# A change to a kernel

A Trainium2 kernel in Tile. Each change is traced through the code before it is run; then its result is given, and at the end why.

## The inputs

From the reference program:

~~~python
D_MODEL = 1024
BATCH = 1
SEQ = 1024
DEPTH = 1
DEC_BATCH = 8
DEC_SEQ = 1
PAST_LEN = 8192
PAGE_SIZE = 128
EXPAND = 2
D_INNER = EXPAND * D_MODEL
HEAD_DIM = 64
N_HEADS = D_INNER // HEAD_DIM
N_GROUPS = 8
HEADS_PER_GROUP = N_HEADS // N_GROUPS
D_STATE = 128
CONV_WIDTH = 4
CONV_DIM = D_INNER + 2 * N_GROUPS * D_STATE
CHUNK = 128
POOL_DIM = D_MODEL
POOL_WINDOWS = (2, 4, 8, 16)
N_POOL_GROUPS = len(POOL_WINDOWS)
POOL_GROUP_DIM = POOL_DIM // N_POOL_GROUPS
POOL_BUF = max(POOL_WINDOWS) - 1
D_FF = -(-8 * D_MODEL // (3 * 256)) * 256
IN_WIDTHS = (D_INNER, CONV_DIM, N_HEADS, POOL_DIM, D_MODEL, D_MODEL)
IN_DIM = sum(IN_WIDTHS)
EPS = 1e-6
kernel_name = 'hybrid_ssd_pool_gated_decoder_step'
_drawn_inputs = setup_inputs
def setup_inputs(seed: int = 0) -> dict:
    key = jax.random.key(seed)
    ks = jax.random.split(key, 24)
    f32 = jnp.float32
    nrm = lambda k, s, sc: jax.random.normal(k, s, f32) * sc
    gain = lambda k, n: 1.0 + nrm(k, (DEPTH, n), 0.05)
    dt0 = jnp.exp(jax.random.uniform(ks[10], (DEPTH, N_HEADS), f32, np.log(1e-3), np.log(1e-1)))
    return {
        'x_prompt': nrm(ks[0], (BATCH, SEQ, D_MODEL), 1.0),
        'x_sample': nrm(ks[1], (DEC_BATCH, DEC_SEQ, D_MODEL), 1.0),
        'state_conv': nrm(ks[2], (DEPTH, DEC_BATCH, CONV_WIDTH - 1, CONV_DIM), 1.0),
        'state_ssm': nrm(ks[3], (DEPTH, DEC_BATCH, N_HEADS, HEAD_DIM, D_STATE), 0.1),
        'state_pool': nrm(ks[4], (DEPTH, DEC_BATCH, POOL_BUF, POOL_DIM), 1.0),
        'norm_mix_pre': gain(ks[5], D_MODEL),
        'norm_mix_post': gain(ks[6], D_MODEL),
        'norm_ffn_pre': gain(ks[7], D_MODEL),
        'norm_ffn_post': gain(ks[8], D_MODEL),
        'w_in': nrm(ks[9], (DEPTH, D_MODEL, IN_DIM), D_MODEL ** -0.5),
        'conv_w': nrm(ks[11], (DEPTH, CONV_WIDTH, CONV_DIM), CONV_WIDTH ** -0.5),
        'conv_b': nrm(ks[12], (DEPTH, CONV_DIM), 0.01),
        'dt_bias': dt0 + jnp.log(-jnp.expm1(-dt0)),
        'a_log': jnp.log(jax.random.uniform(ks[13], (DEPTH, N_HEADS), f32, 1.0, 16.0)),
        'd_skip': 1.0 + nrm(ks[14], (DEPTH, N_HEADS), 0.1),
        'ssm_norm': gain(ks[15], D_INNER),
        'w_pool_group': nrm(ks[16], (DEPTH, N_POOL_GROUPS, POOL_GROUP_DIM, POOL_GROUP_DIM), POOL_GROUP_DIM ** -0.5),
        'pool_scale': 1.0 + nrm(ks[17], (DEPTH, POOL_DIM), 0.1),
        'w_branch_a': nrm(ks[18], (DEPTH, D_INNER, D_MODEL), D_INNER ** -0.5),
        'w_branch_b': nrm(ks[19], (DEPTH, POOL_DIM, D_MODEL), POOL_DIM ** -0.5),
        'w_out': nrm(ks[20], (DEPTH, D_MODEL, D_MODEL), D_MODEL ** -0.5),
        'w_ffn_in': nrm(ks[21], (DEPTH, D_MODEL, 2 * D_FF), D_MODEL ** -0.5),
        'w_ffn_out': nrm(ks[22], (DEPTH, D_FF, D_MODEL), D_FF ** -0.5),
    }
def setup_inputs(seed=0):
    import zlib
    import numpy as np
    out = dict(_drawn_inputs(seed))
    spreads = {}
    factors = {'conv_b': 3.791}
    for name, (base, spread) in spreads.items():
        noise = np.random.default_rng([zlib.crc32(name.encode()), seed]).standard_normal(out[name].shape)
        drawn = base * np.exp(spread * noise) if base else spread * noise
        out[name] = __import__('jax').numpy.asarray(drawn.astype(out[name].dtype))
    for name, factor in factors.items():
        out[name] = (out[name] * factor).astype(out[name].dtype)
    return out
~~~

## The kernel

This version passes the check below. Parts that the changes do not touch are left out, as marked.

~~~python
from contextlib import ExitStack
import concourse.bass as bass
import concourse.tile as tile
from concourse import mybir
from concourse.masks import make_identity
from concourse._compat import with_exitstack
F32 = mybir.dt.float32
F32R = mybir.dt.float32r
AF = mybir.ActivationFunctionType
ALU = mybir.AluOpType
AX = mybir.AxisListType
PSUM = bass.MemoryType.PSUM
DRAM = bass.MemoryType.DRAM
P = 128
SEQ = 1024
NS = 8
T = SEQ + NS
W = T // 3
KT = 8
TH = [slice(i * W, (i + 1) * W) for i in range(3)]
G = 8
# ... lines 22 to 24 left out
UW = 1060
CW = 1056
# ... lines 27 to 30 left out
LTH = (slice(0, 384), slice(384, 768), slice(768, T))
LTOK = (0, 128, 136)
NR = 36
WOUT = [(tuple(range(8)), (4, 5, 6, 7)), ((7, 6, 5, 4, 0, 1, 2, 3), ())]
Q = T // 4
QS = [slice(i * Q, (i + 1) * Q) for i in range(4)]
TOKQ = (0, 128, 130)
FILL = 4
UNITS = [u for i in range(FILL, NFF) for u in [(i, (0, 1))] + [(i - FILL, (1,))] * (i < 2 * FILL)]
PRODS = (("pj", "B11"), ("Sy", "B21"), ("pj", "T2"), ("T", "T1"), ("Sy", "B22"), ("pj", "T3"), ("pj", "T4"))
AHEAD = 4
PN0 = (1, 2, 3, 4, 5, 6, 8, 8, 10, 11, 11, 11)
PN1 = (0, 1, 4, 6, 6, 8, 9, 11, 13, 14)
XE = ((0, 0, 1, 1, 0, 0, 1, 1), (0, 0, 1, 1, 1, 0, 1, 1))
XA = ((1, 1, 1, 1), (0, 1, 1, 1))
FFE = (0, 0, 0, 0, 0, 0, 0, 0)
WSQ = (0, 1, 0, 0)
MIDS = (4, 6, 7)
# ... lines 49 to 59 stand in the diff
PP_GSSM, PP_PSC, PP_CB, PP_CW, PP_D = 32, 48, 56, 88, 216
NPP = 232
WZ, WX, WB, WC, WU, WGA, WGB = 0, 16, 32, 40, 48, 56, 64
def schedule(main, side, at, extra=(), run=None):
    for n, _ in enumerate(main):
        for i, m in enumerate(extra):
            if m == n:
                run(i)
        for _ in range(at.count(n)):
            next(side, None)
# ... lines 70 to 77 stand in the diff
    if side is not None:
# ... lines 79 to 85 stand in the diff
    sync, act, dve, pool, pe = nc.sync, nc.scalar, nc.vector, nc.gpsimd, nc.tensor
    const = ctx.enter_context(tc.tile_pool(name="const", bufs=1))
    rp = ctx.enter_context(tc.tile_pool(name="rp", bufs=NR))
    wp = ctx.enter_context(tc.tile_pool(name="wp", bufs=2))
    dram = ctx.enter_context(tc.tile_pool(name="scr", bufs=1, space=DRAM))
    ps_ctx = ExitStack()
    ps = [ps_ctx.enter_context(tc.tile_pool(name="ps", bufs=2, space=PSUM))]
    xp_ctx = ExitStack()
    xp = xp_ctx.enter_context(tc.tile_pool(name="xp", bufs=4))
    def row(n=T, dt=F32, name="row"):
        return rp.tile([P, n], dt, name=name, tag="R")
    def bank(tag):
        return ps[0].tile([P, 512], F32, name=tag, tag=tag, bufs={"pj": 4, "T": 2, "S": 1, "y": 1}[tag])
    def dbank():
        return ps[0].tile([P, 1024], F32, name="dj", tag="dj", bufs=3)
# ... lines 101 to 107 stand in the diff
        for blk in range(4):
            want(("in", WU + blk), wi[WU + blk], eng=pool if blk == 1 else dve)
        want(("pool", 0), wpool[0], 512)
        for n, name in enumerate(PAIRS):
            for i in range(2):
# ... lines 113 to 129 stand in the diff
                    want(("wo", i, ob), wo[ob], eng=pool if i else dve, rows_=ob in kept)
        for j in range(FILL):
            for i in range(2):
                want(("ff", j, i), wfi[j, i], eng=dve if FFE[2 * j + i] else pool)
        for j, _ in UNITS:
            for i in range(2):
                want(("fr", j, i), wfi[j, i], raw="big" if i else "wr")
        for s in range(len(SLICES)):
            for i in range(2 if s == 0 else 4):
                want(("fo", s, i), wff[i] if s == 0 else wfo[s - 1, i], rows_=s == len(SLICES) - 1)
    stage = {"raw": [], "split": {}, "nd": 0, "ns": 0, "nu": 0}
    def w_dma():
        i = stage["nd"]
        if i < len(plan):
            _, src, n, _, _, kind = plan[i]
            if kind == "big":
                raw = big(n, "wu")
            elif kind == "xp":
                raw = xp.tile([P, T], F32, name="wu", tag="x")[:, :n]
            else:
                raw = wp.tile([P, n], F32, name="wr", tag="wr", bufs=2)
            sync.dma_start(out=raw, in_=src)
            stage["raw"].append(raw)
            stage["nd"] += 1
    def w_split():
        i = stage["ns"]
        if i < len(plan) and plan[i][5] is None:
            _, _, n, eng, rows_, _ = plan[i]
            raw = stage["raw"].pop(0)
            if rows_:
                wh, wl = row(n, F32R, "wh"), row(n, F32R, "wl")
            else:
                wh = wp.tile([P, n], F32R, name="wh", tag="wh", bufs=2)
                wl = wp.tile([P, n], F32R, name="wl", tag="wl", bufs=2)
# ... lines 164 to 168 left out
    def load_w(*key):
        i = stage["nu"]
        assert plan[i][0] == key, (plan[i][0], key)
        if stage["ns"] <= i:
            w_split()
        stage["nu"] += 1
        w_split()
        return stage["split"].pop(i)
# ... lines 177 to 216 left out
    def pcol(base, i):
        return ppt[:, base + i:base + i + 1]
    def mm3(out, wh, wl, xh, xl, start, stop):
        pe.matmul(out, wh, xh, start=start, stop=False)
        pe.matmul(out, wh, xl, start=False, stop=False)
        return pe.matmul(out, wl, xh, start=False, stop=stop)
    def sum_cols(bk, src, toks=TOK, c0=0):
        for i, off in enumerate(toks):
            pe.matmul(bk[:, c0 + i:c0 + i + 1], src[:, off:off + P], ones[:, 0:1], start=True, stop=True)
    def rstd_diag(bk, scale, epst, n=3):
# ... lines 227 to 242 left out
    def rstd_spread(dgs, toks=TOK, fence=None):
        ob = bank("T")
        for i, off in enumerate(toks):
            lo = toks[1] + P - off if i == 2 else 0
# ... lines 247 to 252 left out
    xh = [None] * KT
    xl = [None] * KT
# ... lines 255 to 268 left out
    def in_scale(th, rB):
        los = []
        sl = TH[th]
        for k in range(KT):
# ... lines 273 to 278 left out
            hi = act.copy(out=xh[k][:, sl], in_=x_rows[k][:, sl])
            lo = dve.tensor_tensor(out=xl[k][:, sl], in0=x_rows[k][:, sl], in1=xh[k][:, sl], op=ALU.subtract)
# ... lines 281 to 284 left out
    def in_units(wts, th, mids=()):
        pts = [bank("pj")[:, :W] for _ in wts]
        for k in range(KT):
            bs = slice(k * P, (k + 1) * P)
# ... lines 289 to 294 left out
    def in_unit(wt, th):
        return in_units([wt], th)[0]
    def load_in(blk):
        return load_w("in", blk)
    s_yb = dram.tile([KT, P, T], F32, name="s_yb")
# ... lines 300 to 302 left out
    def pool_proj(gi, first=False):
        us = [row(UW, name="U") for _ in range(2)]
        for U in us:
# ... lines 306 to 310 left out
        def evac(kb, th, pt):
            act.copy(out=us[kb][:, 16 + th * W:16 + (th + 1) * W], in_=pt)
        if first:
# ... lines 314 to 318 left out
            hi = in_scale(0, rB)
            with tc.issue_after(hi):
                ws.append(load_in(WU + 2 * gi + 1))
            for th in range(3):
# ... lines 323 to 325 left out
                pts = in_units(ws, th, {} if th == 2 else {MIDS[0]: lambda: dg.extend(in_rstd(nxt[th])),
# ... lines 327 to 336 left out
    def pool_group(gi, us):
        w = 2 << gi
        ds = []
        for kb in range(2):
            blk = 2 * gi + kb
            U = us[kb]
# ... lines 343 to 352 left out
            while st < w:
                lo = 16 - (w - 2 * st)
# ... lines 355 to 380 left out
    def pool_mix(gi, dh, dl, wts=None):
        wh, wl = wts or load_w("pool", gi)
        for ob in range(2):
            blk = 2 * gi + ob
            yb = row(name="yb")
            for th in range(3):
                pt = dbank() if gi else bank("pj")
                for k in range(2):
                    bs = slice(k * 256 + ob * P, k * 256 + ob * P + P)
# ... lines 390 to 409 left out
        pt = bank(("y", "S", "y")[th])
# ... lines 411 to 415 left out
        return act.copy(out=d4[:, TH[th]], in_=pt[:, :W]).ins
    def dt_phase(cp):
        pd = bank("T")
        for c in range(9):
            cs = slice(c * P, (c + 1) * P) if c < 8 else slice(T - P, T)
            pe.matmul(pd[:, c * 32:(c + 1) * 32], d4[:, cs], id4, start=True, stop=True)
        x3 = row(288, name="dx")
# ... lines 423 to 447 left out
    def dt_phase2(an):
# ... lines 449 to 451 left out
        b1 = bank("T")
        pe.matmul(b1[:, 0:256], tri, dta[:, 0:256], start=True, stop=True)
        pe.matmul(b1[:, 256:512], stri, dta[:, 0:256], start=True, stop=True)
        b2 = bank("T")
        pe.matmul(b2[:, 0:256], ones, dta[:, 0:256], start=True, stop=True)
        acf = acT.rearrange("p c h -> p (c h)")
        act.copy(out=acf, in_=b1[:, 0:256])
# ... lines 459 to 462 left out
        b3 = bank("T")
        pe.transpose(b3[:, 0:P], acf[:, 0:P], ident)
        pe.transpose(b3[:, P:2 * P], acf[:, P:2 * P], ident)
        ar = row(256, name="ar")
        dve.tensor_copy(out=ar, in_=b3[:, 0:256])
        sync.dma_start(out=s_ac.rearrange("(a c) h i -> (c h) a i", a=2), in_=ar.rearrange("p (a i) -> p a i", a=2))
        ea = row(256, name="ea")
        act.activation(out=ea, in_=b3[:, 0:256], func=AF.Exp)
# ... lines 471 to 477 left out
        b4 = bank("T")
        for q_ in range(2):
            for r2 in range(2):
                i = q_ * 2 + r2
                pe.transpose(b4[:16, i * P:(i + 1) * P], dsc[:, q_, r2, :], ident)
        dr = row(32, name="dr")
        drv = dr[:16].rearrange("p (i b) -> p i b", i=4)
        dve.tensor_copy(out=drv, in_=b4[:16].rearrange("p (i t) -> p i t", i=4)[:, :, P - NS:])
        sync.dma_start(out=s_dt.rearrange("q r (h b) -> h (q r) b", b=NS), in_=drv)
# ... lines 487 to 493 stand in the diff
    def t_sums():
        for k in range(4):
            eng = pool if k % 2 else dve
            a, b, c, d = (x_rows[i][:, sl] for i in (k, 4 + k) for sl in (lo_, hi_))
            eng.tensor_tensor(out=d, in0=d, in1=b, op=ALU.subtract)
            eng.tensor_tensor(out=b, in0=b, in1=a, op=ALU.subtract)
            eng.tensor_tensor(out=a, in0=a, in1=d, op=ALU.add)
            eng.tensor_tensor(out=c, in0=c, in1=a, op=ALU.subtract)
    def t_split():
        for k in range(4):
            if k % 2 == 0:
                t2.append((row(dt=F32R, name="t2h"), row(dt=F32R, name="t2l")))
            h, l = (r_[:, k % 2 * H:k % 2 * H + H] for r_ in t2[k // 2])
            act.copy(out=h, in_=x_rows[k][:, lo_])
            dve.tensor_tensor(out=l, in0=x_rows[k][:, lo_], in1=h, op=ALU.subtract)
        for k in range(4):
            h, l = row(dt=F32R, name="t43h"), row(dt=F32R, name="t43l")
            act.copy(out=h, in_=x_rows[4 + k])
            dve.tensor_tensor(out=l, in0=x_rows[4 + k], in1=h, op=ALU.subtract)
# ... lines 513 to 529 stand in the diff
        if name in ("T3", "T4"):
            return tuple(r_[:, hi_ if name == "T3" else lo_] for r_ in t43[k])
# ... lines 532 to 537 stand in the diff
    ring1 = []
    raw1 = {}
    def prep1(i):
        name, pi = items1[i]
        a_, b_ = slice(0, 512), slice(512, 1024)
        if name == "m":
            raw1["m"] = (load_raw("pr", "m", pi),) * 3
        elif pi == 0:
            g_, u_ = load_raw("pr", name, 0), load_raw("pr", name, 1)
            s_ = xp.tile([P, T], F32, name="ws", tag="x")
            raw1[name] = (g_, u_, s_)
            pool.tensor_tensor(out=s_[:, a_], in0=u_[:, a_], in1=u_[:, b_], op=ALU.add)
            pool.tensor_tensor(out=s_[:, b_], in0=s_[:, a_], in1=g_[:, a_], op=ALU.subtract)
        g_, u_, s_ = raw1[name]
        s_ = s_[:, :1024] if name != "m" else s_
        if name == "m":
            del raw1[name]
        elif pi == 1:
            pool.tensor_tensor(out=u_[:, a_], in0=g_[:, a_], in1=u_[:, a_], op=ALU.subtract)
        elif pi == 2:
            pool.tensor_tensor(out=s_[:, b_], in0=g_[:, b_], in1=s_[:, b_], op=ALU.subtract)
        elif pi == 6:
            del raw1[name]
        src = g_[:, a_] if name == "m" else (g_, s_, g_, u_, s_, u_, s_)[pi][:, (a_, b_, b_, a_, a_, b_, b_)[pi]]
        n_ = ("wh", "wl")[i % 2]
        w = wp.tile([P, 1024], F32R, name=n_, tag=n_, bufs=2)
        act.copy(out=w[:, a_], in_=src)
        dve.tensor_tensor(out=w[:, b_], in0=src, in1=w[:, a_], op=ALU.subtract)
        ring1.append(w)
# ... lines 567 to 573 stand in the diff
                pool.memset(r_[:, 0:o], 0.0)
        else:
            o = 0
            rs = [row(name="Z" if name[0] == "z" else "gt") for _ in range(2)]
        return rs, [r_[:, o + t * H:o + t * H + H] for r_ in rs for t in range(2)]
    pair = {}
    items1 = []
    for n, name in enumerate(PAIRS):
        items1 += [(name, pi) for pi in range(7)]
        if n in MIXES:
            items1.append(("m", MIXES[n]))
    def product1(i):
        name, pi = items1[i]
        if name == "m":
            w = ring1.pop(0)
            gi, hl = pend.pop(0)
# ... lines 590 to 592 left out
        if pi == 0:
            pair["rows"], pair["q"] = pair_rows(name)
        q11, q12, q21, q22 = (two_(q_) for q_ in pair["q"])
        w = ring1.pop(0)
        if pi in (0, 1, 3, 4):
            pair[pi] = dbank()
        pt = pair[{2: 0, 5: 3, 6: 4}.get(pi, pi)]
        first = pi in (0, 1, 3, 4)
        for b_ in range(2):
            cs = slice(b_ * Q, b_ * Q + Q)
            o = pt[:, b_ * 512:b_ * 512 + Q]
            for k in range(4):
                h, l = operand1(PROD1[pi], k)
                wh_, wl_ = w[:, k * P:(k + 1) * P], w[:, 512 + k * P:512 + (k + 1) * P]
                pe.matmul(o, wh_, h[:, cs], start=first and k == 0, stop=False, skip_group_check=True)
                pe.matmul(o, wh_, l[:, cs], start=False, stop=False, skip_group_check=True)
                pe.matmul(o, wl_, h[:, cs], start=False, stop=k == 3, skip_group_check=True)
        v = pt.rearrange("p (b c) -> p b c", b=2)[:, :, :Q]
        if pi == 0:
            act.copy(out=q22, in_=v)
        elif pi == 1:
            dve.tensor_tensor(out=q12, in0=q22, in1=v, op=ALU.add)
        elif pi == 2:
            act.copy(out=q11, in_=v)
        elif pi == 3:
            dve.tensor_tensor(out=q22, in0=q12, in1=v, op=ALU.add)
        elif pi == 4:
            dve.tensor_tensor(out=q22, in0=q22, in1=v, op=ALU.add)
        elif pi == 5:
            dve.tensor_tensor(out=q21, in0=q12, in1=v, op=ALU.add)
        else:
            dve.tensor_tensor(out=q12, in0=q12, in1=v, op=ALU.add)
    def conv(U, S, cb):
        def tap(k):
            i = 32 + cb * 4 + k
            return hcw[:, i:i + 1]
# ... lines 629 to 635 stand in the diff
    def finish_pair(name, rs):
        kind = name.rstrip("0123456789")
# ... lines 638 to 648 stand in the diff
                pool.tensor_copy(out=spots(U)[:, :, 0:3], in_=pv_[:, j])
                pool.tensor_copy(out=spots(U)[:, :, 3], in_=nw[:, j])
# ... lines 651 to 664 stand in the diff
        else:
            for j in (1, 0):
                act.activation(out=rs[j], in_=rs[j], func=AF.Tanh, scale=0.5)
                sync.dma_start(out=(s_ga if kind == "ga" else s_gb)[2 * n + j], in_=rs[j])
                yield
    dt_setup()
    us = pool_proj(0, True)
    cp = dt_mm(2)
    t_sums()
    t_split()
    us1 = pool_proj(1)
    t1_split()
    pool_mix(0, *pool_split(pool_group(0, us)))
    an = dt_phase(cp)
    ps_ctx.close()
    ps_ctx = ExitStack()
    ps[0] = ps_ctx.enter_context(tc.tile_pool(name="ps1", bufs=2, space=PSUM))
    x_rows.clear()
# ... lines 683 to 710 stand in the diff
    rBs = ssacc
    srd = [None]
    def ssm_rms(th, step):
        if step == 0:
            bk = bank("T")
            sum_cols(bk, ssacc[:, TH[th]])
            srd[0] = rstd_diag(bk, 1.0 / 2048, eps4)
# ... lines 718 to 779 stand in the diff
        return S[:, SOFF:SOFF + 32].rearrange("p (b k) -> p b k", k=4)[:, :, 0]
    def ssd(g):
        d = grp[g]
        SB, SC, SX = d["B"], d["C"], (d["x0"], d["x1"])
        tb = bank("T")
        bcs = sp.tile([P, 2, NS], F32, name="bcs", tag="bcs", bufs=1)
        for i, S in enumerate((SB, SC)):
            pool.tensor_copy(out=bcs[:, i], in_=samples(S))
        pe.transpose(tb[:16, 0:P], bcs.rearrange("p a b -> p (a b)"), ident)
        bcr = sp.tile([16, P], F32, name="bcr", tag="bcr", bufs=1)
        act.copy(out=bcr, in_=tb[:16, 0:P])
        sync.dma_start(out=s_bc[g].rearrange("a (b n) -> (a b) n", n=P), in_=bcr)
        Y = [row(name="Y") for _ in range(2)]
        hs = slice(4 * g, 4 * g + 4)
# ... lines 794 to 796 left out
        def stage1(c):
            cs = slice(c * P, (c + 1) * P)
            tb = bank("T")
            pe.transpose(tb[:, 0:P], SB[:, cs], ident)
            pe.transpose(tb[:, P:2 * P], SX[0][:, cs], ident)
# ... lines 802 to 827 left out
        def stage2(c, BT, xdt, wx, eA, E):
# ... lines 829 to 852 left out
            if c % 2 == 1:
                for a in range(2):
# ... lines 855 to 857 left out
                    c2 = 1 if c == 1 else 0
# ... lines 859 to 861 left out
        bc = []
        dst = {}
        def v3(t):
            return t.rearrange("p (b n) -> p b n", n=P)
        def decode(a, step):
            hp = 2 * g + a
            if step == 0:
# ... lines 869 to 875 left out
                dve.tensor_tensor(out=dx, in0=samples(SX[a]), in1=dts[:, 0, hp * 8:hp * 8 + 8], op=ALU.mult)
                tmp = row(1024, name="tmp") if a == 0 else bc[0]
                pool.tensor_tensor(out=v3(tmp), in0=v3(bc[0]), in1=b4x(dx, P), op=ALU.mult)
                dve.tensor_tensor(out=v3(st), in0=v3(st), in1=b4x(dts[:, 1, hp * 8:hp * 8 + 8], P), op=ALU.mult)
                dst[a] = (st, tmp)
            elif step == 1:
                st, tmp = dst[a]
                dve.tensor_tensor(out=st, in0=st, in1=tmp, op=ALU.add)
                sync.dma_start(out=o_ssms[hp], in_=v3(st))
                pool.tensor_tensor(out=tmp, in0=st, in1=bc[1], op=ALU.mult)
            else:
                st, tmp = dst.pop(a)
                ys = sp.tile([P, NS], F32, name="ys", tag="ys", bufs=1)
                dve.reduce_sum(out=ys, in_=v3(tmp), axis=AX.X)
                dve.scalar_tensor_tensor(out=Y[a][:, SEQ:T], in0=samples(SX[a]), scalar=pcol(PP_D, hp), in1=ys,
                                         op0=ALU.mult, op1=ALU.add)
        st1 = {}
        for u in range(2 * NCH + 2):
            if u % 2 == 0 and u < 2 * NCH:
                st1[u // 2] = stage1(u // 2)
            if u >= 3 and u % 2 == 1:
                c = (u - 3) // 2
# ... lines 898 to 904 stand in the diff
            if u < 2 * NCH + 1:
                yield
        sync.dma_start(out=o_ssmp[g], in_=hst[0].rearrange("p r q -> p (r q)"))
        for a in range(2):
            blk = 2 * g + a
            dve.tensor_tensor(out=Y[a], in0=Y[a], in1=d[f"z{a}"], op=ALU.mult)
            sync.dma_start(out=s_y[blk], in_=Y[a])
            if blk == 0:
                act.activation(out=ssacc, in_=Y[a], func=AF.Square)
            else:
                q = row(name="q")
                act.activation(out=q, in_=Y[a], func=AF.Square)
# ... lines 917 to 1012 stand in the diff
    xr = {}
    keep = {}
    H2 = 2 * Q
    def chunk(c):
        return slice(c * H2, (c + 1) * H2)
    def load_xr(c):
        xr[c] = []
        for i in range(4):
            r_ = row(name="xr")
            sync.dma_start(out=r_.rearrange("p (o t) -> p o t", o=2), in_=xT[:, 2 * i:2 * i + 2, chunk(c)])
            xr[c].append(r_)
    def sq_add(src, sl, first, eng=pool):
        if first:
            act.activation(out=sacc[:, sl], in_=src, func=AF.Square)
        else:
            q = big(sl.stop - sl.start, "sq")
            act.activation(out=q, in_=src, func=AF.Square)
            eng.tensor_tensor(out=sacc[:, sl], in0=sacc[:, sl], in1=q, op=ALU.add)
    def sum_diag(c):
        bk = bank("T")
        for p in range(2):
            sum_cols(bk, sacc[:, QS[2 * c + p]], TOKQ, 3 * p)
# ... lines 1035 to 1037 left out
    def wout_pass(c):
        order, kept = WOUT[c]
        for i, ob in enumerate(order):
            wh, wl = keep.pop(ob) if ob in keep else load_w("wo", c, ob)
# ... lines 1042 to 1045 left out
            dst = mo[c][ob // 2][:, ob % 2 * H2:ob % 2 * H2 + H2]
            for p in range(2):
                pt = bank("pj")[:, :Q]
                for k in range(KT):
                    bs = slice(k * P, (k + 1) * P)
# ... lines 1051 to 1055 left out
    B = [{}, {}]
# ... lines 1057 to 1059 left out
        elif name in ("B22", "B21"):
# ... lines 1061 to 1064 left out
    def pair(name):
        return row(dt=F32R, name=name + "h"), row(dt=F32R, name=name + "l")
    def post_norm(c):
# ... lines 1068 to 1070 left out
        for i in range(4):
            r_ = mo[c][i]
# ... lines 1073 to 1087 left out
        B[c].update(B11=pair("b11"), B2=[pair("b2") for _ in range(2)], T=[pair("bt") for _ in range(4)])
# ... lines 1089 to 1094 left out
        def split(h, l, src, eng=dve):
            act.copy(out=h, in_=src)
            eng.tensor_tensor(out=l, in0=src, in1=h, op=ALU.subtract)
# ... lines 1098 to 1131 left out
    def fill_units():
        for j in range(FILL):
            wgt = [load_w("ff", j, i) for i in range(2)]
            wk = row(name="wk")
            pts = []
            for i, (wh, wl) in enumerate(wgt):
                for p in range(2):
                    pt = bank("pj")[:, :Q]
                    for k in range(KT):
                        bs = slice(k * P, (k + 1) * P)
# ... lines 1142 to 1152 left out
    def prep(u, pi):
# ... lines 1154 to 1156 left out
        g_, u_, s_ = sums[u]
        lo_, hi_ = slice(0, 512), slice(512, 1024)
        if pi == 0:
            src = g_[:, lo_]
        elif pi == 1:
            src = g_[:, hi_]
        elif pi == 2:
            dve.tensor_tensor(out=s_[:, lo_], in0=u_[:, lo_], in1=u_[:, hi_], op=ALU.add)
            src = s_[:, hi_]
            dve.tensor_tensor(out=src, in0=s_[:, lo_], in1=g_[:, lo_], op=ALU.subtract)
        elif pi == 3:
            src = s_[:, lo_]
        elif pi == 4:
            src = s_[:, hi_]
            dve.tensor_tensor(out=src, in0=g_[:, hi_], in1=src, op=ALU.subtract)
        elif pi == 5:
            src = s_[:, lo_]
            dve.tensor_tensor(out=src, in0=g_[:, lo_], in1=u_[:, lo_], op=ALU.subtract)
        else:
            src = u_[:, hi_]
# ... lines 1177 to 1180 left out
        else:
            n_ = ("wh", "wl")[t]
            w = wp.tile([P, 1024], F32R, name=n_, tag=n_, bufs=2)
        act.copy(out=w[:, lo_], in_=src)
# ... lines 1185 to 1188 left out
    def product(i):
        u, pi = slots[i]
        j, cs = UNITS[u]
# ... lines 1192 to 1230 left out
        act.copy(out=h, in_=raw)
# ... lines 1232 to 1234 left out
    def ffn_out(s, ths=TH, last=False):
# ... lines 1236 to 1239 left out
        for wi_ in range(1024 // cw):
# ... lines 1241 to 1243 left out
            wh, wl = w_
            for o2 in range(cw // P):
# ... lines 1246 to 1250 left out
                for sl in ths:
                    n = sl.stop - sl.start
                    pt = bank("pj")[:, :n]
                    for k in range(nk):
                        bs = slice(k * cw + o2 * P, k * cw + o2 * P + P)
# ... lines 1256 to 1268 left out
    def finish(sl, toks):
        hr = []
        n = sl.stop - sl.start
        for i in range(0, KT, 2):
            r_ = row(2 * n, name="hr").rearrange("p (o t) -> p o t", o=2)
# ... lines 1274 to 1281 left out
        for ob in range(KT):
# ... lines 1283 to 1305 left out
        for _ in ffn_out(s):
# ... lines 1307 to 1310 left out
    side = None
    for sl, toks in zip(LTH, ((0, 128, 256), (0, 128, 256), LTOK)):
        interleave(ffn_out(s, (sl,), True), side, 1)
        side = finish(sl, toks)
    for _ in side:
        pass
_OUTS = {
    "yT": (P, KT, T), "o_conv": (G, P, 4, 27), "o_ssmp": (G, P, 256), "o_ssms": (16, P, NS, P),
    "o_poolp": (P, KT, 15), "o_pools": (P, KT, NS, 15),
}
def layout(inputs):
    import numpy as np
    a = {k: np.asarray(v) for k, v in inputs.items()}
    c = np.ascontiguousarray
    o = {}
    x = np.concatenate([a["x_prompt"][0], a["x_sample"][:, 0]], 0)
    o["xT"] = c(x.T.reshape(KT, P, T).transpose(1, 0, 2))
    def blocks(w, n):
        k = w.shape[0] // P
        return c(w.reshape(k, P, w.shape[1] // n, n).transpose(2, 1, 0, 3))
    w_in = a["w_in"][0]
    main = np.concatenate([w_in[:, :6144], w_in[:, 6176:]], 1)
# ... lines 1333 to 1340 stand in the diff
    wd = a["w_ffn_out"][0]
    o["wff"] = blocks(wd[:256], 512)
    o["wfo"] = np.stack([blocks(w, 256) for w in wd[256:].reshape(5, 512, 1024)])
    def cols(v):
        return v.reshape(-1, P).T
    cw = a["conv_w"][0].reshape(4, 32, P).transpose(2, 1, 0).reshape(P, 128)
    dk = np.repeat(a["d_skip"][0].reshape(16, 2).T, 64, axis=0)
    o["pp"] = c(np.concatenate([cols(a["norm_mix_pre"][0]), cols(a["norm_mix_post"][0]),
                                cols(a["norm_ffn_pre"][0]), cols(a["norm_ffn_post"][0]),
                                cols(a["ssm_norm"][0]), cols(a["pool_scale"][0]), cols(a["conv_b"][0]),
                                cw, dk], 1))
    o["rows"] = np.concatenate([a["dt_bias"][0], a["a_log"][0]])
    sc = a["state_conv"][0].reshape(24, 32, P).transpose(1, 2, 0)
    order = [[16 + g, 24 + g, 2 * g, 2 * g + 1] for g in range(G)]
    o["prevc"] = c(sc[np.array(order)].transpose(0, 2, 1, 3).reshape(G, P, 4, NS, 3))
    o["prevp"] = c(a["state_pool"][0].reshape(NS, 15, KT, P).transpose(3, 2, 0, 1))
    o["sssm"] = c(a["state_ssm"][0].reshape(NS, 16, P, P).transpose(1, 2, 0, 3))
    return o
def unlayout(r):
    import numpy as np
    c = np.ascontiguousarray
    y = r["yT"].transpose(2, 1, 0).reshape(T, 1024)
    oc = r["o_conv"].transpose(3, 0, 2, 1)
    conv = np.concatenate([oc[:, :, 2:4].reshape(27, 2048), oc[:, :, 0].reshape(27, 1024),
# ... lines 1365 to 1369 left out
    return tuple(c(v) for v in (y[None, :SEQ], y[SEQ:, None], conv[None, None, :3],
                                ssmp, poolp, conv[3:].reshape(1, NS, 3, 4096), ssms, pools))
# ... lines 1372 to 1383 left out
~~~

## The check

Each version is built for the chip and then run in the instruction-level simulator with its race detector on. The run must end, and the outputs must be finite and agree with the reference within bounds. A version can fail by a data race, a semaphore race, a deadlock, NaN or inf, wrong values, a read of memory that it has not written, or a refusal by the build. The simulator fills memory that was never written with NaN and refuses most reads of bytes that still belong to an earlier tile. Tile gives a tile its slot at its first write; tiles of one tag take their slots in the order in which the code first writes them, while other ready work may be reordered; a deadlock over slots is found when the kernel is built.

## Change 1, to the kernel above

~~~diff
--- before.py
+++ after.py
@@ -49,11 +49,8 @@
 PREP = (13, 13, 13)
 TPOOL = (((0,), ()), ((), (0, 1)))
 H = T // 2
-ZS = (0, 1, 2, 3, 4, 5, 6, 7)
-GREG = 2
-PAIRS = ("ga0 u2 x0 z0 ga1 u3 x1 z1 ga2 x2 z2 ga3 x3 z3 gb0 x4 z4 gb1 x5 z5 gb2 x6 z6 x7 z7").split()
-PAIRS = [p for p in PAIRS if p[0] != "z" or int(p[1:]) in ZS]
-MIXES = {0: 1, 4: 2, 8: 3}
+PAIRS = ("ga0 u2 z0 u3 ga1 x0 z1 x1 b0 z2 c0 ga2 x2 z3 x3 z4 b1 c1 ga3 x4 z5 x5 gb0 b2 z6 c2 gb1 x6 x7 z7 b3 gb2 c3 gb3").split()
+MIXES = {0: 1, 2: 2, 5: 3}
 RING = 3
 PROD1 = ("B11", "T2", "B21", "T3", "T1", "T4", "B22")
 PP_G1, PP_GPOST, PP_GFFN, PP_GFPOST = 0, 8, 16, 24
@@ -70,8 +67,8 @@
     for _ in side:
         pass
 def interleave(main, side, steps):
-    for _ in main:
-        for _ in range(steps if side is not None else 0):
+    for n, _ in enumerate(main):
+        for _ in range(int((n + 1) * steps) - int(n * steps) if side is not None else 0):
             if next(side, StopIteration) is StopIteration:
                 side = None
                 break
@@ -79,7 +76,7 @@
         for _ in side:
             pass
 @with_exitstack
-def layer_kernel(ctx: ExitStack, tc: tile.TileContext, xT, wi, wdt, wpool, wba, wbb, wo, wfi,
+def layer_kernel(ctx: ExitStack, tc: tile.TileContext, xT, wi, wdt, wpool, wbr, wo, wfi,
                  wff, wfo, pp, rows, prevc, prevp, sssm,
                  yT, o_conv, o_ssmp, o_ssms, o_poolp, o_pools):
     nc = tc.nc
@@ -101,7 +98,7 @@
     plan = []
     def pair_base(name):
         kind = name.rstrip("0123456789")
-        return {"ga": WGA, "gb": WGB, "u": WU, "x": WX, "z": WZ}[kind] + 2 * int(name[len(kind):])
+        return {"ga": WGA, "gb": WGB, "u": WU, "x": WX, "z": WZ, "b": WB, "c": WC}[kind] + 2 * int(name[len(kind):])
     def want(key, src, n=1024, eng=dve, rows_=False, raw=None):
         plan.append((key, src if len(src.shape) == 2 else src.rearrange("p k c -> p (k c)"), n, eng, rows_, raw))
     def plan_weights():
@@ -113,17 +110,9 @@
                 want(("pr", name, i), wi[pair_base(name) + i], raw="xp" if i else "wr")
             if n in MIXES:
                 want(("pr", "m", MIXES[n]), wpool[MIXES[n]], 512, raw="wr")
-        for g in range(G):
-            for blk in (WB + g, WC + g):
-                want(("in", blk), wi[blk])
-            if g not in ZS:
-                for i in range(2):
-                    want(("in", WZ + 2 * g + i), wi[WZ + 2 * g + i])
-        for ob in range(KT - GREG, KT):
-            want(("in", WGB + ob), wi[WGB + ob])
-        for qi in range(6):
-            for obp in range(4):
-                want(("br", qi, obp), wba[qi, obp] if qi < 4 else wbb[qi - 4, obp], eng=pool if qi == 0 else dve)
+        for s in range(3):
+            for ob in range(KT):
+                want(("br", s, ob), wbr[s, ob], eng=dve if s == 2 else pool)
         for i, (order, kept) in enumerate(WOUT):
             for ob in order:
                 if i == 0 or ob not in WOUT[0][1]:
@@ -487,7 +476,6 @@
         for r2 in range(2):
             sync.dma_start(out=dts[r2 * 64:(r2 + 1) * 64],
                            in_=s_dt[:, r2, :].unsqueeze(0).broadcast_to([64, 2, P]))
-    s_b12 = dram.tile([2, 4, P, H], F32, name="s_b12")
     lo_, hi_ = slice(0, H), slice(H, T)
     t2 = []
     t43 = []
@@ -513,17 +501,8 @@
             t43.append((h, l))
     def t1_split():
         for k in range(4):
-            for i, r_ in enumerate((xh[k], xl[k])):
-                sync.dma_start(out=s_b12[i, k], in_=r_[:, hi_].bitcast(F32))
-        for k in range(4):
             act.copy(out=xh[k][:, hi_], in_=x_rows[k][:, hi_])
             dve.tensor_tensor(out=xl[k][:, hi_], in0=x_rows[k][:, hi_], in1=xh[k][:, hi_], op=ALU.subtract)
-    def restore():
-        for k in range(4):
-            for i, r_ in enumerate((xh[k], xl[k])):
-                sync.dma_start(out=r_[:, hi_].bitcast(F32), in_=s_b12[i, k])
-        t2.clear()
-        t43.clear()
     def operand1(name, k):
         if name == "T2":
             return tuple(r_[:, k % 2 * H:k % 2 * H + H] for r_ in t2[k // 2])
@@ -532,6 +511,8 @@
         i = k if name in ("B11", "T1") else 4 + k
         return tuple(r_[:, hi_ if name in ("T1", "B22") else lo_] for r_ in (xh[i], xl[i]))
     s_x = dram.tile([16, P, CW], F32, name="s_x")
+    s_b = dram.tile([G, P, CW], F32, name="s_b")
+    s_c = dram.tile([G, P, CW], F32, name="s_c")
     s_z = dram.tile([16, P, T], F32, name="s_z")
     s_ga = dram.tile([KT, P, T], F32, name="s_ga")
     s_gb = dram.tile([KT, P, T], F32, name="s_gb")
@@ -567,7 +548,7 @@
     def two_(ap):
         return ap.rearrange("p (b c) -> p b c", b=2)
     def pair_rows(name):
-        if name[0] in "ux":
+        if name[0] in "uxbc":
             o = 16 if name[0] == "u" else 3
             rs = [row(UW, name="U") for _ in range(2)]
             for r_ in rs:
@@ -629,7 +610,10 @@
         act.activation(out=S[:, :CW], in_=U[:, 0:CW], func=AF.Identity, scale=tap(0), bias=hcw[:, cb:cb + 1])
         for k in range(1, 4):
             dve.scalar_tensor_tensor(out=S[:, :CW], in0=U[:, k:k + CW], scalar=tap(k), in1=S[:, :CW], op0=ALU.mult, op1=ALU.add)
+            if k < 3:
+                yield
         act.activation(out=U[:, 0:CW], in_=S[:, :CW], func=AF.Tanh)
+        yield
         dve.scalar_tensor_tensor(out=S[:, :CW], in0=U[:, 0:CW], scalar=1.0, in1=S[:, :CW], op0=ALU.add, op1=ALU.mult)
     def spots(U):
         return U[:, SOFF:SOFF + 32].rearrange("p (b k) -> p b k", k=4)
@@ -638,11 +622,19 @@
         n = int(name[len(kind):])
         if kind == "u":
             pend.append((n, pool_split(pool_group(n, rs))))
-        elif kind == "x":
+        elif kind in "xbc":
+            if kind == "x":
+                src = [(n, 2), (n, 3)]
+                cbs, dst = (2 * n, 2 * n + 1), s_x
+            else:
+                src = [(2 * n, "bc".index(kind)), (2 * n + 1, "bc".index(kind))]
+                cbs = tuple((16 if kind == "b" else 24) + 2 * n + j for j in range(2))
+                dst = s_b if kind == "b" else s_c
             pv_ = const.tile([P, 2, NS, 3], F32, name="pvx", tag="pvx", bufs=1)
-            sync.dma_start(out=pv_, in_=prevc[n][:, 2:4])
             cs_ = const.tile([P, 2, 27], F32, name="csx", tag="csx", bufs=1)
             nw = const.tile([P, 2, NS], F32, name="nwx", tag="nwx", bufs=1)
+            for j in range(2):
+                sync.dma_start(out=pv_[:, j], in_=prevc[src[j][0]][:, src[j][1]])
             for j in (1, 0):
                 U = rs[j]
                 pool.tensor_copy(out=nw[:, j], in_=U[:, 3 + SEQ:3 + T])
@@ -651,14 +643,18 @@
                 pool.tensor_copy(out=cs_[:, j].rearrange("p (b k) -> p b k", k=3),
                                  in_=U[:, SEQ - 1:SEQ + 35].rearrange("p (b k) -> p b k", k=4)[:, :, 1:4])
                 S = row(UW, name="S")
-                conv(U, S, 2 * n + j)
-                sync.dma_start(out=s_x[2 * n + j], in_=S[:, :CW])
-                yield
-            sync.dma_start(out=o_conv[n][:, 2:4], in_=cs_)
+                yield from conv(U, S, cbs[j])
+                sync.dma_start(out=dst[2 * n + j], in_=S[:, :CW])
+                if j:
+                    yield
+            for j in range(2):
+                sync.dma_start(out=o_conv[src[j][0]][:, src[j][1]], in_=cs_[:, j])
+            yield
         elif kind == "z":
             for j in (1, 0):
                 t = row(name="tz")
                 act.activation(out=t, in_=rs[j], func=AF.Tanh, scale=0.5)
+                yield
                 dve.scalar_tensor_tensor(out=rs[j], in0=t, scalar=1.0, in1=rs[j], op0=ALU.add, op1=ALU.mult)
                 sync.dma_start(out=s_z[2 * n + j], in_=rs[j])
                 yield
@@ -683,28 +679,63 @@
     pend = [(1, pool_split(pool_group(1, us1)))]
     for i in range(RING):
         prep1(i)
-    tail = iter(())
+    tails = []
+    def step_tail():
+        while tails and next(tails[0], StopIteration) is StopIteration:
+            tails.pop(0)
+    s_y = dram.tile([16, P, T], F32, name="s_y")
+    s_bc = dram.tile([G, 2, NS * P], F32, name="s_bc")
+    SRC = ([s_yb[k] for k in range(8)], [s_y[k] for k in range(8)], [s_y[8 + k] for k in range(8)])
+    ops = [[None] * 8 for _ in range(3)]
+    raws = {}
+    def fetch(s, k):
+        raws[s, k] = row(name="qr")
+        sync.dma_start(out=raws[s, k], in_=SRC[s][k])
+    def split_op(s, k):
+        r_ = raws.pop((s, k))
+        h = row(dt=F32R, name="qh")
+        l = row(dt=F32R, name="ql")
+        if s == 0:
+            act.copy(out=h, in_=r_)
+            dve.tensor_tensor(out=l, in0=r_, in1=h, op=ALU.subtract)
+        else:
+            gain = pcol(PP_GSSM, 8 * s - 8 + k)
+            act.activation(out=h, in_=r_, func=AF.Copy, scale=gain)
+            dve.scalar_tensor_tensor(out=l, in0=r_, scalar=gain, in1=h, op0=ALU.mult, op1=ALU.subtract)
+        ops[s][k] = (h, l)
     for i, (name, pi) in enumerate(items1):
         if i + RING < len(items1):
             prep1(i + RING)
         product1(i)
-        next(tail, None)
+        step_tail()
+        if i == len(items1) - 6:
+            t2.clear()
+            fetch(0, 0)
+            split_op(0, 0)
+            fetch(0, 1)
+        elif i == len(items1) - 3:
+            xh[:4], xl[:4] = [None] * 4, [None] * 4
+            for k in range(1, 4):
+                split_op(0, k)
+                fetch(0, k + 1)
+        elif i == len(items1) - 2:
+            t43.clear()
+            for k in range(4, 7):
+                split_op(0, k)
+                fetch(0, k + 1)
         if name != "m" and pi == 6:
-            for _ in tail:
-                pass
-            tail = finish_pair(name, pair["rows"])
+            tails.append(finish_pair(name, pair["rows"]))
             if name == PAIRS[1]:
                 dt_phase2(an)
-    for _ in tail:
-        pass
+    while tails:
+        step_tail()
     pair.clear()
     xp_ctx.close()
     ps_ctx.close()
     ps_ctx = ctx.enter_context(ExitStack())
     ps[0] = ps_ctx.enter_context(tc.tile_pool(name="ps2", bufs=2, space=PSUM))
-    restore()
-    s_y = dram.tile([16, P, T], F32, name="s_y")
-    s_bc = dram.tile([G, 2, NS * P], F32, name="s_bc")
+    xh[:], xl[:] = [None] * KT, [None] * KT
+    split_op(0, 7)
     ssd_ctx = ExitStack()
     sp = ssd_ctx.enter_context(tc.tile_pool(name="sp", bufs=2))
     ssacc = const.tile([P, T], F32, name="ssacc")
@@ -718,62 +749,10 @@
         else:
             act.copy(out=ssacc[:, TH[th]], in_=rstd_spread(srd[0]))
     grp = [dict() for _ in range(G)]
-    def conv_proj(g):
-        d = grp[g]
-        pvc = sp.tile([P, 2, NS, 3], F32, name="pvc", tag="pvc", bufs=1)
-        sync.dma_start(out=pvc, in_=prevc[g][:, 0:2])
-        cs = sp.tile([P, 2, 27], F32, name="cs", tag="cs", bufs=1)
-        for j, (key, blk, cb) in enumerate((("B", WB + g, 16 + g), ("C", WC + g, 24 + g))):
-            wt = load_in(blk)
-            U = row(UW, name="U")
-            pool.memset(U[:, 0:3], 0.0)
-            us = spots(U)
-            pool.tensor_copy(out=us[:, :, 0:3], in_=pvc[:, j])
-            for th in range(3):
-                pt = in_unit(wt, th)
-                if th < 2:
-                    act.copy(out=U[:, 3 + th * W:3 + (th + 1) * W], in_=pt)
-                else:
-                    act.copy(out=U[:, 3 + 2 * W:3 + SEQ], in_=pt[:, :W - NS])
-                    act.copy(out=us[:, :, 3], in_=pt[:, W - NS:])
-                if th < 2:
-                    yield
-            pool.tensor_copy(out=cs[:, j].rearrange("p (b k) -> p b k", k=3),
-                             in_=U[:, SEQ - 1:SEQ + 35].rearrange("p (b k) -> p b k", k=4)[:, :, 1:4])
-            S = row(UW, name="S")
-            d[key] = S
-            conv(U, S, cb)
-            if j == 1:
-                sync.dma_start(out=o_conv[g][:, 0:2], in_=cs)
-                for i in range(2):
-                    d[f"x{i}"] = row(UW, name="SX")
-                    sync.dma_start(out=d[f"x{i}"][:, :CW], in_=s_x[2 * g + i])
-            yield
-    def z_proj(g):
-        d = grp[g]
-        for j in range(2):
-            wt = load_in(WZ + 2 * g + j)
-            Z = row(name="Z")
-            d[f"z{j}"] = Z
-            for th in range(3):
-                pt = in_unit(wt, th)
-                act.activation(out=Z[:, TH[th]], in_=pt, func=AF.Tanh, scale=0.5)
-                dve.scalar_tensor_tensor(out=Z[:, TH[th]], in0=Z[:, TH[th]], scalar=1.0, in1=pt,
-                                         op0=ALU.add, op1=ALU.mult)
-                yield
-    def group_proj(g):
-        yield from conv_proj(g)
-        if g not in ZS:
-            yield from z_proj(g)
-    def gates():
-        for ob in range(KT - GREG, KT):
-            wt = load_in(WGB + ob)
-            gt = row(name="gt")
-            for th in range(3):
-                pt = in_unit(wt, th)
-                act.activation(out=gt[:, TH[th]], in_=pt, func=AF.Tanh, scale=0.5)
-                yield
-            sync.dma_start(out=s_gb[ob], in_=gt)
+    def load_group(g):
+        for key, src in (("B", s_b[g]), ("C", s_c[g]), ("x0", s_x[2 * g]), ("x1", s_x[2 * g + 1])):
+            grp[g][key] = row(UW, name="S" + key)
+            sync.dma_start(out=grp[g][key][:, :CW], in_=src)
     def b4x(ap, n):
         return ap.unsqueeze(2).broadcast_to([P, ap.shape[1], n])
     def samples(S):
@@ -898,7 +877,9 @@
                 stage2(c, *st1.pop(c))
             if u in (4, 6, 8, 10, 12, 14):
                 decode(int(u >= 10), (u - 4) // 2 % 3)
-            if u == 15 and g in ZS:
+            if u == 14 and g + 1 < G:
+                load_group(g + 1)
+            if u == 15:
                 for a in range(2):
                     d[f"z{a}"] = row(name="Z")
                     sync.dma_start(out=d[f"z{a}"], in_=s_z[2 * g + a])
@@ -917,96 +898,95 @@
                 pool.tensor_tensor(out=ssacc, in0=ssacc, in1=q, op=ALU.add)
         d.clear()
         yield
-    quarters = [("a", q) for q in range(4)] + [("b", q) for q in range(2)]
-    qraw = {}
-    def load_quarter(i):
-        kind, q = quarters[i]
-        src = s_y if kind == "a" else s_yb
-        qraw[i] = []
-        for j in range(4):
-            r_ = row(name="qr")
-            sync.dma_start(out=r_, in_=src[4 * q + j])
-            qraw[i].append(r_)
-        nxt_q[0] = ([], [])
-    def split_quarter(i, j):
-        kind, q = quarters[i]
-        r_ = qraw[i][j]
-        h = row(dt=F32R, name="qh")
-        l = row(dt=F32R, name="ql")
-        if kind == "b":
-            act.copy(out=h, in_=r_)
-            dve.tensor_tensor(out=l, in0=r_, in1=h, op=ALU.subtract)
-        else:
-            gain = pcol(PP_GSSM, 4 * q + j)
-            act.activation(out=h, in_=r_, func=AF.Copy, scale=gain)
-            dve.scalar_tensor_tensor(out=l, in0=r_, scalar=gain, in1=h, op0=ALU.mult, op1=ALU.subtract)
-        nxt_q[0][0].append(h)
-        nxt_q[0][1].append(l)
-        if j == 3:
-            del qraw[i]
-    nxt_q = [None]
-    for _ in group_proj(0):
-        pass
-    for g in range(1, G):
-        interleave(group_proj(g), ssd(g - 1), 3 if g - 1 in ZS else 2)
-    interleave(gates(), ssd(G - 1), 3)
-    load_quarter(0)
-    for j in range(4):
-        split_quarter(0, j)
-    ssd_ctx.close()
-    lp = ctx.enter_context(tc.tile_pool(name="lp", bufs=4))
+    lp = []
     def big(n=T, name="big", dt=F32):
-        return lp.tile([P, n], dt, name=name, tag="big")
-    m = [None] * KT
+        return lp[0].tile([P, n], dt, name=name, tag="big")
     mh = [None] * 8
     ml = [None] * 8
+    s_ma = dram.tile([KT, P, T], F32, name="s_ma")
+    s_mb = dram.tile([KT, P, T], F32, name="s_mb")
     def part(rows_, name, q4, k):
         i = q4 * 2 + k // 4
         if rows_[i] is None:
             rows_[i] = row(dt=F32R, name=name)
         return rows_[i][:, k % 4 * Q:k % 4 * Q + Q]
-    for qi, (kind, q) in enumerate(quarters):
-        qh, ql = nxt_q[0]
-        for obp in range(4):
-            wh, wl = load_w("br", qi, obp)
-            if obp == 0 and qi + 1 < len(quarters):
-                load_quarter(qi + 1)
-            for o2 in range(2):
-                ob = 2 * obp + o2
-                if 3 <= ob <= 6 and qi + 1 < len(quarters):
-                    split_quarter(qi + 1, ob - 3)
-                if qi == 0:
-                    m[ob] = row(name="m")
-                if qi == 1 and 1 <= ob <= 6:
-                    ssm_rms((ob - 1) // 2, (ob - 1) % 2)
-                for pi, sl in enumerate(TH if qi < 5 else QS):
-                    n = sl.stop - sl.start
-                    if qi >= 3:
-                        gt = big(n, "gl")
-                        sync.dma_start(out=gt, in_=(s_ga if kind == "a" else s_gb)[ob][:, sl])
-                    pt = bank("pj")[:, :n]
-                    for k in range(4):
-                        bs = slice(k * 256 + o2 * P, k * 256 + o2 * P + P)
-                        mm3(pt, wh[:, bs], wl[:, bs], qh[k][:, sl], ql[k][:, sl], k == 0, k == 3)
-                    if qi == 0:
-                        act.copy(out=m[ob][:, sl], in_=pt)
-                    elif kind == "a":
-                        dve.tensor_tensor(out=m[ob][:, sl], in0=m[ob][:, sl], in1=pt, op=ALU.add)
-                        if q == 3:
-                            dve.scalar_tensor_tensor(out=gt, in0=gt, scalar=1.0, in1=rBs[:, sl],
-                                                     op0=ALU.add, op1=ALU.mult)
-                            dve.tensor_tensor(out=m[ob][:, sl], in0=m[ob][:, sl], in1=gt, op=ALU.mult)
-                    else:
-                        dve.scalar_tensor_tensor(out=gt, in0=gt, scalar=1.0, in1=pt,
-                                                 op0=ALU.add, op1=ALU.mult)
-                        dve.tensor_tensor(out=m[ob][:, sl], in0=m[ob][:, sl], in1=gt, op=ALU.add)
-                        if q == 1:
-                            hi, lo = part(mh, "mh", pi, ob), part(ml, "ml", pi, ob)
-                            act.activation(out=hi, in_=m[ob][:, sl], func=AF.Copy, scale=0.5)
-                            dve.scalar_tensor_tensor(out=lo, in0=m[ob][:, sl], scalar=0.5,
-                                                     in1=hi, op0=ALU.mult, op1=ALU.subtract)
-        del qh, ql
-    del m
+    def branch(s):
+        for ob in range(KT):
+            wh, wl = load_w("br", s, ob)
+            if s == 2:
+                gt, ma, mb = (big(name=n_) for n_ in ("gl", "ma", "mb"))
+                for r_, d_ in ((gt, s_ga), (ma, s_ma), (mb, s_mb)):
+                    sync.dma_start(out=r_, in_=d_[ob])
+                sls = QS
+            else:
+                gt = row(name="gl")
+                if s == 0:
+                    sync.dma_start(out=gt, in_=s_gb[ob])
+                sls = TH
+            pts = [None] * len(sls)
+            if s == 2 and ob == 0:
+                for th in range(3):
+                    ssm_rms(th, 0)
+                    ssm_rms(th, 1)
+            def mms(i, k):
+                sl = sls[i]
+                if k == 0:
+                    pts[i] = bank("pj")[:, :sl.stop - sl.start]
+                bs = slice(k * P, (k + 1) * P)
+                h, l = ops[s][k]
+                mm3(pts[i], wh[:, bs], wl[:, bs], h[:, sl], l[:, sl], k == 0, k == 7)
+            def evac(i):
+                sl, pt = sls[i], pts[i]
+                g_ = gt[:, sl]
+                if s == 0:
+                    dve.scalar_tensor_tensor(out=g_, in0=g_, scalar=1.0, in1=pt, op0=ALU.add, op1=ALU.mult)
+                elif s == 1:
+                    act.copy(out=g_, in_=pt)
+                else:
+                    m_ = ma[:, sl]
+                    dve.tensor_tensor(out=m_, in0=m_, in1=pt, op=ALU.add)
+                    dve.scalar_tensor_tensor(out=g_, in0=g_, scalar=1.0, in1=rBs[:, sl], op0=ALU.add, op1=ALU.mult)
+                    dve.tensor_tensor(out=m_, in0=m_, in1=g_, op=ALU.mult)
+                    pool.tensor_tensor(out=m_, in0=m_, in1=mb[:, sl], op=ALU.add)
+                    hi, lo = part(mh, "mh", i, ob), part(ml, "ml", i, ob)
+                    act.activation(out=hi, in_=m_, func=AF.Copy, scale=0.5)
+                    dve.scalar_tensor_tensor(out=lo, in0=m_, scalar=0.5, in1=hi, op0=ALU.mult, op1=ALU.subtract)
+            edge = ob == 0 or ob == KT - 1
+            if edge and s < 2 or ob == 0:
+                for k in range(8):
+                    for i in range(len(sls)):
+                        mms(i, k)
+                    if ob == KT - 1:
+                        ops[s][k] = None
+                        if k == 0:
+                            fetch(s + 1, 0)
+                        if k < 7:
+                            fetch(s + 1, k + 1)
+                        split_op(s + 1, k)
+                    if k in (2, 5):
+                        yield
+                for i in range(len(sls)):
+                    evac(i)
+                yield
+            else:
+                for i in range(len(sls)):
+                    for k in range(8):
+                        mms(i, k)
+                    evac(i)
+                    yield
+            if s < 2:
+                sync.dma_start(out=(s_mb, s_ma)[s][ob], in_=gt)
+    def chain(g0, g1):
+        for g in range(g0, g1):
+            yield from ssd(g)
+    load_group(0)
+    interleave(branch(0), chain(0, 4), 3.4)
+    interleave(branch(1), chain(4, 8), 3.4)
+    ssd_ctx.close()
+    lp.append(ctx.enter_context(tc.tile_pool(name="lp", bufs=4)))
+    for _ in branch(2):
+        pass
+    ops.clear()
     s_h = dram.tile([KT, P, T], F32, name="s_h")
     sacc = ssacc
     mo = [[None] * 4, [None] * 4]
@@ -1333,8 +1313,8 @@
     o["wi"] = blocks(main, P)
     o["wdt"] = blocks(w_in[:, 6144:6176], 32)[0]
     o["wpool"] = c(a["w_pool_group"][0].reshape(4, 2, P, 256).transpose(0, 2, 1, 3))
-    o["wba"] = np.stack([blocks(w, 256) for w in a["w_branch_a"][0].reshape(4, 512, 1024)])
-    o["wbb"] = np.stack([blocks(w, 256) for w in a["w_branch_b"][0].reshape(2, 512, 1024)])
+    wa = a["w_branch_a"][0]
+    o["wbr"] = np.stack([blocks(w, P) for w in (a["w_branch_b"][0], wa[:1024], wa[1024:])])
     o["wo"] = blocks(a["w_out"][0], P)
     wf = a["w_ffn_in"][0]
     o["wfi"] = np.stack([blocks(wf[:, :NFF * P], P), blocks(wf[:, NFF * P:], P)], 1)
~~~

### Trace

1. Hunks, in order.
- Constants: `PAIRS` gains b0-b3, c0-c3 and gb3, and `MIXES` becomes {0:1, 2:2, 5:3}.
- `interleave` takes a fractional step.
- The signature, `layout` and `plan_weights` use `wbr` [3, 8, P, 8, 128].
- `s_b12` and `restore` go; `s_b` and `s_c` arrive.
- `pair_rows` and `finish_pair` cover b and c, and `conv` becomes a generator.
- `tails` is a queue. `fetch`/`split_op` move operands through rows of tag R (36 slots).
- `conv_proj`, `z_proj` and `gates` go; `load_group` replaces them.
- `branch(s)` replaces the quarter loop: banks "pj", rows `gt`, DRAM `s_ma` and `s_mb`, pool `lp` later.

2. Does `pend` hold the right entry at each mix? The pair order is ga0(0), m1, u2(1), z0(2), m2, u3(3), ga1(4), x0(5), m3. The ga0 tail yields twice: at m1 and at u2 pi 0. It ends at u2 pi 1. The u2 tail is appended after pi 6 and runs whole at z0 pi 0, so pend = [(2)] before m2. The z0 tail takes four yields (m2, u3 pi 0-2). The u3 tail runs at ga1 pi 0, so pend = [(3)] before m3. `pend.pop(0)` finds 1, 2, 3. `dt_phase2` still follows u2 with the ga0 tail finished, as before.

3. R slots in the pair phase. xh/xl take 16, t2 takes 4 and t43 takes 8: 28, leaving 8. The row count of `pool_split` is not printed; two high and two low make 4. At x0 pi 0 the memsets take two rows while gt0 and gt1 of ga1 wait for their tail: 28+4+4 = 36. The old order reached the same 36 at z0 (U0, S, Z0, Z1 plus pend 4). At m3: x0 2 + pend 4 + yb 1 = 35, equal to the old ga1 mix. This fits exactly, with no rise over the old peak.

4. Do slow tails pile up? An x/b/c tail has 3+1 yields for j=1, 3 for j=0 and one last: 8 against 7 items. By hand: the x1 tail fills b0 pi 0-6 and z2 pi 0; b0 starts at z2 pi 1 and ends its yields at c0 pi 1; z2 runs c0 pi 2-5. At c0 pi 0 live: c0 2, z2 2, b0's U0 and S = 6 of 8. The worst later run, x6 x7 z7 b3: x7 starts at z7 pi 1, so at b3 pi 0 live are b3 2, z7 2, U0, S: again 6. c1 with ga3 and x4 gives 6. The backlog never exceeds the free rows.

5. b/c contents. `pair_base` gives WB+2n and WC+2n. `cbs` gives 16+2n+j or 24+2n+j, matching the removed 16+g and 24+g. `prevc` order [16+g, 24+g, 2g, 2g+1] matches index 0/1 for b/c and 2/3 for x. `o_conv` uses the same indices. In `U`, `nw` is copied out before `spots(U)` is overwritten, as for x. `conv` is now only called through `yield from`, so it does run. Single-slot `pvx`, `csx` and `nwx` are safe since only `tails[0]` advances.

6. The last pair gb3. i = len-7 is pi 0, so len-6 is pi 1 (T2): `t2.clear()` follows its only use. len-3 is pi 4 (T1), the last use of xh[0:4]; B22 reads 4+k. len-2 is pi 5 (T4): `t43.clear()` follows. Fetches go 0,1 | 2,3,4 | 5,6,7, with splits 0 | 1-3 | 4-6 and 7 after the pool change; each `raws.pop` has its key. Rows after pi 1: 24 + c3 3 + gb3 2 + 3 = 32. `s_yb[0..7]` is complete since m3. Removing `restore` leaves no later reader of xh: `xh[:], xl[:]` are set to None and `in_unit` has no remaining caller there.

7. Plan order. After the pairs come ("br", s, ob) for s 0-2 and ob 0-7, and `branch` calls `load_w("br", s, ob)` in that order. `blocks(w, P)` of a 1024x1024 gives [8, P, 8, 128], so wh[:, k*128:] is K block k: right. `SRC` rows: s=0 pairs branch_b with s_yb, s=1 wa[:1024] with s_y[0..7], s=2 the rest. The gain column 8s-8+k gives 0-7 and 8-15. The code mapping kernel arguments to layout names is left out; nothing printed disagrees.

8. Is s_y written, in program order, before it is fetched? NCH is not printed; SEQ/128 gives 8. `ssd` then yields for u=0..16 (17) plus one: 18, and four groups make 72 calls; `s_y[6]` and `s_y[7]` are written in call 72. `branch(0)` yields 3 per ob (ob 0: k=2, k=5, end). After ob 6: 21 yields, int(71.4) = 71 calls. In ob 7, k=0 to 2 fetch s_y[0..3], written by groups 0 and 1. Then yield 22 gives int(74.8) = 74, so call 72 runs. s_y[6] is fetched at k=5 and s_y[7] at k=6, both later. This is close, but in order; group 7 and s_y[14], s_y[15] behave identically in `branch(1)`.

9. `load_group(g+1)` at u=14 writes :CW of four rows; s_b, s_c and s_x are complete by then. `samples` reads up to column 1055 if SOFF is 1027, inside 1056. z rows come at u=15, before `Y*z`. Group 4 is loaded by ssd(3), and group 0 explicitly.

10. R slots with ssd, counted as held until a group ends: ops 16, S rows 4, Y 2, z 2, next group 4, bc 2, gt 1, q 1 = 32. In ob 7 a raw row adds one: 33. At k=0, before q exists: ops 14, two qr, qh, ql, gt, and 14 for ssd = 33. The old code held 16+14+U+q = 32. The hidden ssd lines could hold a few more, yet three remain.

11. PSUM: s<2 edges hold three "pj" banks, and s=2 ob 0 holds four of four. `ssm_rms` uses "T". W=344 fp32 fits a 2 KiB bank, and each interleaved group has its own bank, so one group's start cannot clear another's bits as the Trainium skill's PSUM page describes.

12. Branch arithmetic. s=0: (1+gb)*pt to s_mb; s=1: pt to s_ma; s=2: (ma+pt)*(1+ga)*rBs+mb, split with 0.5. This equals the old sequence. Pool touches only SBUF `m_` and `mb`. rms runs after chain(4, 8), so ssacc is complete, and before the first evac. `big` has 4 slots for gl, ma and mb; the three names are rebound before their DMAs write, so old tiles need nothing later. mh/ml 16 + ops 16 = 32 rows. "wo" 0 as prefetch is not kept, so it takes no rows.

13. Weighing: no certain fault found. The riskiest new access is the fetch of s_y[6] in ob 7, closed by the yield at `if k in (2, 5)` after 71 calls. Row pressure in unseen ssd lines is the residual deadlock risk. The forecast is a pass.

Verdict before the run: it passes the check (chance of passing: 83 in 100).

### Result

The version passed the check.

## Why change 1 passed

A near version produced NaN or inf:

~~~text
NonfiniteError: s_y_1017 has 132096 nan elements, 100%
~~~

From that version to this one:

~~~diff
--- before.py
+++ after.py
@@ -68,6 +68,6 @@
         pass
 def interleave(main, side, steps):
-    for _ in main:
-        for _ in range(steps if side is not None else 0):
+    for n, _ in enumerate(main):
+        for _ in range(int((n + 1) * steps) - int(n * steps) if side is not None else 0):
             if next(side, StopIteration) is StopIteration:
                 side = None
@@ -981,6 +981,6 @@
             yield from ssd(g)
     load_group(0)
-    interleave(branch(0), chain(0, 4), 3)
-    interleave(branch(1), chain(4, 8), 3)
+    interleave(branch(0), chain(0, 4), 3.4)
+    interleave(branch(1), chain(4, 8), 3.4)
     ssd_ctx.close()
     lp.append(ctx.enter_context(tc.tile_pool(name="lp", bufs=4)))
~~~

The tightest place is the last pass of `branch(0)`. With `ob == KT - 1`, `fetch(s + 1, k + 1)` reads `s_y[k + 1]` while `ssd` is still producing those blocks.

Taking the unprinted NCH as SEQ/128 = 8, each `ssd(g)` yields 17 times in its loop and once at the end. The `s_y` stores therefore fall in its 18th call, and `s_y[6]` and `s_y[7]` are stored in call 72 of `chain(0, 4)`. The fetch of `s_y[6]` comes at k=5, after the 22nd yield of `branch(0)`, the one at k=2.

`interleave(branch(0), chain(0, 4), 3.4)` by then allows int(22 * 3.4) = 74 steps, enough for all 72 calls. The fractional count in `interleave` makes 3.4 usable. `branch(1)` with `chain(4, 8)` has the same margin for `s_y[14]`.

The near version used 3: 66 calls before `s_y[6]` and 69 before `s_y[7]`, both short of 72. The read is then traced before the write, so it finds unwritten DRAM. The message fits: 132096 = 128 * 1032, one whole `s_y` block, 100% NaN. It does not say which block; `s_y[6]`, fetched first, is likely.

The rule comes from the checker's fill of unwritten memory with NaN and from the code's order: a load traced before its store has no dependency on it.

On a chip. No chip run of this version is shown, and a pass in the simulator leaves that open.

The trace in hindsight. The forecast was right, and step 8 decided it: 18 calls per group, 71 calls after ob 6, and call 72 run at the 22nd yield before `s_y[6]` at k=5. Recounted, these agree, and the near version's NaN confirms that this was the narrow place.

Step 8 assumed NCH = 8. Step 10's total rests on left-out `ssd` lines; it also leaves out the printed `tmp` row and the unprinted `st`. Step 3 rests on the unprinted row count of `pool_split`. Step 7 left open the mapping of arguments to layout names. The pass settles that slots suffice for the build and that this mapping works, but not the exact row peaks.

To carry over. Where one generator fetches DRAM blocks that an interleaved generator writes, count the producer's calls up to each store and the calls made before each fetch, for the last block as well as the first.
